# A change to a kernel

A Trainium2 kernel in Tile. Each change is traced through the code before it is run; then its result is given, and at the end why.

## The inputs

From the reference program:

~~~python
D_MODEL = 1024
BATCH = 1
SEQ = 1024
DEPTH = 2
CHUNK = 64
Q_BLOCK = 128
N_MIXERS = 2
ATTN_HEADS = 8
ATTN_HEAD_DIM = D_MODEL // (2 * ATTN_HEADS)
ATTN_V_DIM = 2 * ATTN_HEAD_DIM
ROPE_THETA = 10000.0
LAMBDA_STD = 0.1
D_RNN = D_MODEL
RG_BLOCK = 256
RG_HEADS = D_RNN // RG_BLOCK
CONV_WIDTH = 4
RG_C = 8.0
D_FF = 4 * D_MODEL
NORM_EPS = 1e-6
SUBLN_EPS = 1e-5
kernel_name = "hybrid_diffattn_rglru_streaming"
_first_inputs = setup_inputs
_narrow_inputs = setup_inputs
~~~

The reference program's inputs, by name, type and shape:

~~~text
x: float32 [1, 1024, 1024]
mix_norm_g: float32 [2, 1024]
mlp_norm_g: float32 [2, 1024]
attn_w_qkv: float32 [1, 1024, 3072]
attn_w_o: float32 [1, 1024, 1024]
attn_lq1: float32 [1, 64]
attn_lk1: float32 [1, 64]
attn_lq2: float32 [1, 64]
attn_lk2: float32 [1, 64]
attn_subln_g: float32 [1, 128]
rec_w_x: float32 [1, 1024, 1024]
rec_w_y: float32 [1, 1024, 1024]
rec_conv_w: float32 [1, 4, 1024]
rec_conv_b: float32 [1, 1024]
rec_w_a: float32 [1, 4, 256, 256]
rec_b_a: float32 [1, 1024]
rec_w_i: float32 [1, 4, 256, 256]
rec_b_i: float32 [1, 1024]
rec_lambda: float32 [1, 1024]
rec_w_o: float32 [1, 1024, 1024]
mlp_w1: float32 [2, 1024, 4096]
mlp_w2: float32 [2, 4096, 1024]
final_norm_g: float32 [1024]
~~~

## The kernel

This version passes the check below. Parts that the changes do not touch are left out, as marked.

~~~python
import math
from contextlib import ExitStack
import numpy as np
import concourse.bass as bass
import concourse.tile as tile
from concourse import mybir
from concourse.masks import make_identity
F32 = mybir.dt.float32
F32R = mybir.dt.float32r
AF = mybir.ActivationFunctionType
ALU = mybir.AluOpType
AX = mybir.AxisListType
P = 128
D = 1024
S = 1024
NK = D // P
NT = S // P
H = 8
HD = 64
DFF = 4096
CH = 512
EPS = 1e-6
SUBLN_EPS = 1e-5
LAMBDA_INIT = 0.8 - 0.6 * math.exp(-0.3 * 0)
NEG = -3.0e38
def rope_tables():
    inv = np.float32(1.0) / np.power(10000.0, np.arange(0, HD, 2) / HD).astype(np.float32)
    ang = np.arange(S, dtype=np.float32)[:, None] * inv[None, :]
    cos = np.cos(ang.astype(np.float64)).astype(np.float32).T
    sin = np.sin(ang.astype(np.float64)).astype(np.float32).T
    c = np.concatenate([cos, cos, cos, cos], axis=0)
    s = np.concatenate([-sin, sin, -sin, sin], axis=0)
    return np.ascontiguousarray(c), np.ascontiguousarray(s)
class Trunk:
    def __init__(self, ctx, tc, ins, out):
        self.tc, self.nc, self.ins, self.out = tc, tc.nc, ins, out
        self.const = ctx.enter_context(tc.tile_pool(name="const", bufs=1))
        self.big = ctx.enter_context(tc.tile_pool(name="big", bufs=1))
        self.small = ctx.enter_context(tc.tile_pool(name="small", bufs=4))
        self.ps = ctx.enter_context(tc.tile_pool(name="ps", bufs=1, space=bass.MemoryType.PSUM))
        self.ps1 = ctx.enter_context(tc.tile_pool(name="ps1", bufs=2, space=bass.MemoryType.PSUM))
        self.n = 0
        self.turn = 0
        self.w_lo = None
    def t4(self, name, dt=F32, shape=(P, 1024), tag="T"):
        self.n += 1
        return self.big.tile(list(shape), dt, tag=tag, name=f"{name}_{self.n}", bufs=BUFS[tag])
    def raw(self, src, shape):
        t = self.t4("raw", F32, shape, "R")
        self.nc.sync.dma_start(out=t, in_=src)
# ... lines 51 to 62 stand in the diff
    def split(self, src, shape, name, tag="T", hi_eng=None, lo_eng=None):
        nc = self.nc
        hi = self.t4(name + "h", F32R, shape, tag)
        lo = self.t4(name + "l", F32R, shape, tag)
        if hi_eng is None:
            nc.scalar.activation(out=hi, in_=src, func=AF.Copy)
        else:
            hi_eng.tensor_copy(out=hi, in_=src)
        (lo_eng or nc.vector).tensor_tensor(out=lo, in0=src, in1=hi.bitcast(F32), op=ALU.subtract)
        return hi, lo
    def mm3(self, out, lh, ll, rh, rl, start, stop):
        mm = self.nc.tensor.matmul
        mm(out, lh, rh, start=start, stop=False)
        mm(out, lh, rl, start=False, stop=False)
        mm(out, ll, rh, start=False, stop=stop)
    def w_cols(self, w, c0):
        raw = self.raw(w[:, c0 : c0 + P].rearrange("(k p) m -> p k m", p=P), (P, NK, P))
        return self.split(raw, (P, NK, P), "w", "W", lo_eng=self.w_lo)
    def setup(self):
        nc, ins, c = self.nc, self.ins, self.const
        self.ident = c.tile([P, P], F32, name="ident")
        make_identity(nc, self.ident)
        self.ones = c.tile([P, 1], F32, name="ones")
# ... lines 86 to 88 left out
    def load_columns(self, names, part):
        nc, ins, c = self.nc, self.ins, self.const
        rows = self.t4("rows", F32, (P, P))
        at = 0
        for name in names:
            src = ins[name]
            src = src.rearrange("o a (k p) -> (o a k) p", p=P) if len(src.shape) == 3 else src.rearrange("a (k p) -> (a k) p", p=P)
# ... lines 96 to 99 left out
        ps = self.acc1()
# ... lines 101 to 104 left out
    def vec(self, name, k, n=1):
        part, at = self.col[name]
        return self.cols[part][:, at + k : at + k + n]
    def lambda_full(self):
        nc, ins = self.nc, self.ins
        l4 = self.t4("l4", F32, (P, 4, HD))
        for i, n in enumerate(("attn_lq1", "attn_lk1", "attn_lq2", "attn_lk2")):
            nc.sync.dma_start(out=l4[:, i, :], in_=ins[n].to_broadcast([P, HD]))
        pr = self.t4("lpr", F32, (P, 2, HD))
        nc.vector.tensor_tensor(out=pr, in0=l4[:, 0::2, :], in1=l4[:, 1::2, :], op=ALU.mult)
        sm = self.sm("lsum", 2, 1)
        nc.vector.tensor_reduce(out=sm, in_=pr, axis=AX.X, op=ALU.add)
        base = self.sm("lbase", 2, 1)
        nc.vector.memset(base, math.e)
        ex = self.sm("lexp", 2, 1)
        nc.gpsimd.tensor_tensor(out=ex, in0=base, in1=sm, op=ALU.pow)
        self.neglam = self.const.tile([P, 1], F32, name="neglam")
        nc.vector.scalar_tensor_tensor(out=self.neglam, in0=ex[:, 1:2], scalar=LAMBDA_INIT, in1=ex[:, 0:1],
                                       op0=ALU.subtract, op1=ALU.subtract)
    def rsqrt_small(self, src, scale, eps, w):
        nc = self.nc
        ms = self.sm("ms", w)
        nc.vector.tensor_scalar(out=ms, in0=src, scalar1=scale, scalar2=eps, op0=ALU.mult, op1=ALU.add)
        r = self.sm("rstd", w)
        nc.gpsimd.tensor_tensor(out=r, in0=ms, in1=self.mhalf[:, :w], op=ALU.pow)
        return r
    def load_transpose(self, t):
# ... lines 132 to 141 stand in the diff
        nc.vector.tensor_scalar(out=ms, in0=self.ss[:, t : t + 1], scalar1=1.0 / D, scalar2=EPS, op0=ALU.mult, op1=ALU.add)
        nc.gpsimd.tensor_tensor(out=self.rs[:, t : t + 1], in0=ms, in1=self.mhalf[:, :1], op=ALU.pow)
    def scaled_split(self, src, col, hi, lo):
        nc = self.nc
        nc.scalar.activation(out=hi, in_=src, func=AF.Copy, scale=col)
        nc.vector.scalar_tensor_tensor(out=lo, in0=src, scalar=col, in1=hi.bitcast(F32), op0=ALU.mult, op1=ALU.subtract)
    def norm_begin(self):
        self.new_xg = [None] * NK
        self.ssacc = None
    def norm_block(self, k, x, gname, g0):
        nc = self.nc
        hi, lo = self.t4("xgh", F32R), self.t4("xgl", F32R)
        self.scaled_split(x, self.vec(gname, g0 + k), hi, lo)
        self.new_xg[k] = (hi, lo)
        if self.ssacc is None:
            self.ssacc = self.t4("ssacc")
            nc.scalar.activation(out=self.ssacc, in_=x, func=AF.Square)
        else:
            sq = self.t4("sq")
            nc.scalar.activation(out=sq, in_=x, func=AF.Square)
            nc.vector.tensor_tensor(out=self.ssacc, in0=self.ssacc, in1=sq, op=ALU.add)
    def spread(self, r):
        nc = self.nc
        rb = self.t4("rstdb")
        for half in range(2):
            pb = self.acc1()
            for j in range(4):
                t = half * 4 + j
                nc.tensor.matmul(pb[:, j * P : (j + 1) * P], r[:, t : t + 1].to_broadcast([P, P]), self.ident,
# ... lines 171 to 203 stand in the diff
        self.ss = self.const.tile([P, NT], F32, name="ss0")
        self.rs = self.const.tile([P, NT], F32, name="rs0")
        self.v = []
        for c in range(2):
            parts = []
            if c == 0:
                self.load_transpose(0)
# ... lines 211 to 217 stand in the diff
            for t in range(NT):
                ts = slice(t * P, (t + 1) * P)
                ps = self.acc1()
                for k in range(NK):
                    wh, wl = parts[k // 2]
                    xh, xl = self.xg[k]
                    self.mm3(ps, xh[:, ts], xl[:, ts], wh[:, k % 2, :], wl[:, k % 2, :], k == 0, k == NK - 1)
                if c == 0 and t + 2 < NT:
                    self.load_transpose(t + 2)
                nc.scalar.activation(out=vt[t // 2][:, t % 2, :], in_=ps, func=AF.Copy, scale=self.rs[:, t : t + 1])
            self.v.append(vt)
    def load_rope(self):
        nc = self.nc
        cos, sin = rope_tables()
        self.cos, self.sin = self.t4("cos"), self.t4("sin")
        nc.sync.dma_start(out=self.cos, in_=nc.inline_tensor(cos, name="rope_cos").ap())
        nc.sync.dma_start(out=self.sin, in_=nc.inline_tensor(sin, name="rope_sin").ap())
# ... lines 235 to 276 stand in the diff
        qs, k1, k2 = self.qk[h]
        sums = self.sm("sums", 2)
        nmax = self.sm("nmax", 2)
        p = [self.t4("p"), self.t4("p")]
        cols = slice(i * P, (i + 1) * P)
        def products(c, out):
            rows = slice(c * HD, (c + 1) * HD)
            for c0 in range(0, n, CH):
                c1 = min(n, c0 + CH)
                nc.tensor.matmul(out[:, c0:c1], qs[c][:, cols], k2[c][:, c0:c1], start=True, stop=False)
                nc.tensor.matmul(out[:, c0:c1], qs[c][rows, cols], k1[rows, c0:c1], start=False, stop=True)
        def exps(c, src):
# ... lines 289 to 308 stand in the diff
        nc.vector.scalar_tensor_tensor(out=f, in0=sums[:, 0:1], scalar=r[:, 1:2], in1=self.neglam, op0=ALU.mult, op1=ALU.mult)
        nc.vector.scalar_tensor_tensor(out=p[0][:, :n], in0=p[1][:, :n], scalar=f, in1=p[0][:, :n], op0=ALU.mult, op1=ALU.add)
        return p[0], r
# ... lines 312 to 324 stand in the diff
        v = self.v[h // 4]
        e = slice((h % 4) * P, (h % 4 + 1) * P)
        for j in range(i + 1):
            nc.tensor.matmul(ps[:, :P], aT[:, j * P : (j + 1) * P], v[j // 2][:, j % 2, e], start=(j == 0), stop=(j == i))
# ... lines 329 to 398 stand in the diff
            xt = [self.raw(x[t * P : (t + 1) * P, :], (P, D)) for t in range(half * 4, half * 4 + 4)]
            for k in range(NK):
                ps = self.acc1()
# ... lines 402 to 429 stand in the diff
        nc.vector.tensor_tensor(out=hl, in0=u, in1=hh.bitcast(F32), op=ALU.subtract)
        return hh, hl
    def mlp(self, layer, done, last):
        nc = self.nc
# ... lines 434 to 448 stand in the diff
        if last:
            self.final_group(prev, w2, (NG - 1) * CH)
        else:
            self.out_group(prev, w2, (NG - 1) * CH, done)
    def final_group(self, hs, w, r0):
        nc = self.nc
        gb = self.raw(self.ins["final_norm_g"][None, :].to_broadcast([P, D]), (P, D))
        ws = []
        for f in range(4):
            raw = self.raw(w[r0 + f * P : r0 + (f + 1) * P, :], (P, D))
            ws.append(self.split(raw, (P, D), "w2"))
        def turned(t):
            ps = self.acc2()
            for k in range(NK):
                nc.tensor.transpose(ps[:, k * P : (k + 1) * P], self.x[k][:, t * P : (t + 1) * P], self.ident)
            a = self.t4("xn")
            nc.scalar.activation(out=a, in_=ps, func=AF.Copy)
            return a
        xn = []
        for t in range(NT):
            ts = slice(t * P, (t + 1) * P)
            ps = self.acc2()
            for c in range(2):
                cs = slice(c * CH, (c + 1) * CH)
# ... lines 473 to 478 left out
            sq = self.t4("fsq")
            ss = self.sm("fss", 2)
            for c in range(2):
                cs = slice(c * CH, (c + 1) * CH)
# ... lines 483 to 487 left out
            for c in range(2):
                cs = slice(c * CH, (c + 1) * CH)
                nc.vector.scalar_tensor_tensor(out=xn[t][:, cs], in0=xn[t][:, cs], scalar=r, in1=gb[:, cs], op0=ALU.mult, op1=ALU.mult)
                (nc.sync if c == 0 else nc.scalar).dma_start(out=self.out[0, ts, cs], in_=xn[t][:, cs])
    def rec_constants(self):
# ... lines 493 to 496 left out
        na = self.sm("rc_a", 8, 1)
        nc.vector.tensor_tensor(out=na, in0=lam, in1=neg, op=ALU.min)
        base = self.sm("rc_b", 8, 1)
        nc.vector.memset(base, math.e)
        e = self.sm("rc_e", 8, 1)
        nc.gpsimd.tensor_tensor(out=e, in0=base, in1=na, op=ALU.pow)
        d = self.sm("rc_d", 8, 1)
        nc.vector.tensor_scalar(out=d, in0=e, scalar1=2.0, scalar2=None, op0=ALU.add)
        nc.vector.reciprocal(out=d, in_=d)
        z = self.sm("rc_z", 8, 1)
        nc.vector.tensor_tensor(out=z, in0=e, in1=d, op=ALU.mult)
        z2 = self.sm("rc_z2", 8, 1)
        nc.vector.tensor_tensor(out=z2, in0=z, in1=z, op=ALU.mult)
        s = self.sm("rc_s", 8, 1)
        nc.vector.tensor_scalar(out=s, in0=z2, scalar1=1.0 / 21, scalar2=None, op0=ALU.mult)
        for m in range(19, 1, -2):
            nc.vector.scalar_tensor_tensor(out=s, in0=s, scalar=1.0 / m, in1=z2, op0=ALU.add, op1=ALU.mult)
        nc.vector.scalar_tensor_tensor(out=s, in0=s, scalar=1.0, in1=z, op0=ALU.add, op1=ALU.mult)
        mx = self.sm("rc_m", 8, 1)
# ... lines 516 to 525 stand in the diff
        for i in range(3):
            d = 3 - i
# ... lines 528 to 537 stand in the diff
        nc.gpsimd.tensor_tensor(out=t, in0=t, in1=y, op=ALU.mult)
# ... lines 539 to 590 stand in the diff
            for j in range(2):
                nc.vector.scalar_tensor_tensor(out=hs[j], in0=gates[j], scalar=0.5, in1=hs[j], op0=ALU.mult, op1=ALU.mult)
                prev.append(self.split(hs[j], (P, S), "ys", lo_eng=nc.gpsimd))
        self.out_group(prev, wo, 3 * 256, done)
        self.w_lo = None
    def run(self, ctx):
        nc, tc = self.nc, self.tc
        self.setup()
        self.col, self.cols = {}, []
        self.load_columns(("mix_norm_g",), 0)
        self.load_and_project_v()
        self.load_columns(("mlp_norm_g", "rec_conv_w", "rec_conv_b", "rec_b_a", "rec_b_i", "rec_lambda", "attn_subln_g"), 1)
        self.g08 = self.const.tile([P, 1], F32, name="g08")
        self.nc.vector.tensor_scalar(out=self.g08, in0=self.vec("attn_subln_g", 0), scalar1=1.0 - LAMBDA_INIT,
                                     scalar2=None, op0=ALU.mult)
        self.lambda_full()
        self.load_rope()
        self.rec_constants()
        self.attention()
        wo = self.ins["attn_w_o"][0]
        self.norm_begin()
        self.out_group(self.os, wo, 512, lambda m: self.norm_block(m, self.x[m], "mlp_norm_g", 0))
        def to_rec(m):
            if m == 0:
                self.norm_begin()
            self.norm_block(m, self.x[m], "mix_norm_g", 8)
        self.mlp(0, to_rec, False)
        def to_mlp(m):
            if m == 0:
                self.norm_begin()
# ... lines 621 to 626 stand in the diff
        "rec_lambda", "rec_w_o", "mlp_w1", "mlp_w2", "final_norm_g"]
def build(tc, ins, out):
    with ExitStack() as ctx:
        Trunk(ctx, tc, ins, out).run(ctx)
def kernel(**inputs):
    import concourse.bacc as bacc
    from concourse.bass_utils import run_bass_kernel_spmd
    nc = bacc.Bacc("TRN2", target_bir_lowering=False, num_devices=1, dynamic_dma_scratch_size=1024)
    arrays, ins = {}, {}
    for name in _INS:
        a = np.ascontiguousarray(inputs[name])
        arrays[f"in_{name}_dram"] = a
        ins[name] = nc.dram_tensor(f"in_{name}_dram", a.shape, mybir.dt.from_np(a.dtype), kind="ExternalInput").ap()
    out = nc.dram_tensor("out_dram", (1, S, D), F32, kind="ExternalOutput").ap()
    with tile.TileContext(nc, schedule_with_timeline_sim=True) as tc:
        build(tc, ins, out)
    r = run_bass_kernel_spmd(nc, [arrays], core_ids=[0])
    return r.results[0]["out_dram"]
~~~

## The check

Each version is built for the chip and then run in the instruction-level simulator with its race detector on. The run must end, and the outputs must be finite and agree with the reference within bounds. A version can fail by a data race, a semaphore race, a deadlock, NaN or inf, wrong values, a read of memory that it has not written, or a refusal by the build. The simulator fills memory that was never written with NaN and refuses most reads of bytes that still belong to an earlier tile. Tile gives a tile its slot at its first write; tiles of one tag take their slots in the order in which the code first writes them, while other ready work may be reordered; a deadlock over slots is found when the kernel is built.

## Change 1, to the kernel above

~~~diff
--- before.py
+++ after.py
@@ -51,12 +51,12 @@
         return t
     def sm(self, name, w, bufs=4):
         return self.small.tile([P, w], F32, tag=name, name=name, bufs=bufs)
-    def acc2(self, tag=None):
+    def acc2(self):
         self.n += 1
-        if tag is None:
-            self.turn += 1
-            tag = "SSG"[self.turn % 3]
-        return self.ps.tile([P, 1024], F32, tag=tag, name=f"acc_{self.n}", bufs={"S": 2, "G": 1}[tag])
+        return self.ps.tile([P, 1024], F32, tag="S", name=f"acc_{self.n}", bufs=2)
+    def accg(self):
+        self.n += 1
+        return self.ps.tile([P, 512], F32, tag="G", name=f"acg_{self.n}", bufs=2)
     def acc1(self):
         self.n += 1
         return self.ps1.tile([P, 512], F32, tag="B", name=f"acb_{self.n}")
@@ -132,10 +132,12 @@
         nc = self.nc
         ts = slice(t * P, (t + 1) * P)
         xt = self.raw(self.ins["x"][0][ts, :], (P, D))
-        ps = self.acc2("S")
-        for k in range(NK):
-            nc.tensor.transpose(ps[:, k * P : (k + 1) * P], xt[:, k * P : (k + 1) * P], self.ident)
-            self.scaled_split(ps[:, k * P : (k + 1) * P], self.vec("mix_norm_g", k), self.xg[k][0][:, ts], self.xg[k][1][:, ts])
+        ps = self.acc2()
+        for k0 in range(0, NK, 4):
+            for k in range(k0, k0 + 4):
+                nc.tensor.transpose(ps[:, k * P : (k + 1) * P], xt[:, k * P : (k + 1) * P], self.ident)
+            for k in range(k0, k0 + 4):
+                self.scaled_split(ps[:, k * P : (k + 1) * P], self.vec("mix_norm_g", k), self.xg[k][0][:, ts], self.xg[k][1][:, ts])
         sq = self.t4("xsq")
         nc.scalar.activation(out=sq, in_=xt, func=AF.Square, accum_out=self.ss[:, t : t + 1])
         ms = self.sm("ms", 1)
@@ -171,33 +173,46 @@
                                  start=True, stop=True)
             nc.scalar.activation(out=rb[:, half * CH : (half + 1) * CH], in_=pb, func=AF.Copy)
         return rb
-    def norm_end(self):
-        nc = self.nc
-        ps = self.acc1()
-        for j in range(NT):
-            nc.tensor.matmul(ps[:, j : j + 1], self.ssacc[:, j * P : (j + 1) * P], self.ones, start=True, stop=True)
-        return self.spread(self.rsqrt_small(ps[:, :NT], 1.0 / D, EPS, NT))
-    def gemm_steps(self, ps, wh, wl, xs, sel):
+    def norm_later(self):
+        nc = self.nc
+        ssacc = self.ssacc
+        got = []
+        def get():
+            if not got:
+                ps = self.acc1()
+                for j in range(NT):
+                    nc.tensor.matmul(ps[:, j : j + 1], ssacc[:, j * P : (j + 1) * P], self.ones, start=True, stop=True)
+                got.append(self.spread(self.rsqrt_small(ps[:, :NT], 1.0 / D, EPS, NT)))
+            return got[0]
+        return get
+    def gemm_steps(self, w, xs, sel, evict, tag=None):
+        wh, wl = w
         n = len(xs)
         mm = self.nc.tensor.matmul
-        for k, (xh, xl) in enumerate(xs):
-            a, b = wh[:, k, sel], wl[:, k, sel]
-            for half in range(2):
-                cs = slice(half * CH, (half + 1) * CH)
-                mm(ps[:, cs], a, xh[:, cs], start=(k == 0), stop=False)
-                mm(ps[:, cs], a, xl[:, cs], start=False, stop=False)
-            for half in range(2):
-                cs = slice(half * CH, (half + 1) * CH)
-                mm(ps[:, cs], b, xh[:, cs], start=False, stop=(k == n - 1))
-            yield
-    def gemm_block(self, wh, wl, xs, sel):
-        ps = self.acc2()
-        for _ in self.gemm_steps(ps, wh, wl, xs, sel):
+        if tag is None:
+            self.turn += 1
+            tag = "SSG"[self.turn % 3]
+        if tag == "S":
+            groups = [(self.acc2(), slice(0, S))]
+        else:
+            groups = [(self.accg(), slice(half * CH, (half + 1) * CH)) for half in range(2)]
+        for ps, span in groups:
+            parts = [(slice(c - span.start, c - span.start + CH), slice(c, c + CH)) for c in range(span.start, span.stop, CH)]
+            for k, (xh, xl) in enumerate(xs):
+                a, b = wh[:, k, sel], wl[:, k, sel]
+                for pc, cs in parts:
+                    mm(ps[:, pc], a, xh[:, cs], start=(k == 0), stop=False)
+                    mm(ps[:, pc], a, xl[:, cs], start=False, stop=False)
+                for pc, cs in parts:
+                    mm(ps[:, pc], b, xh[:, cs], start=False, stop=(k == n - 1))
+                if k == n - 1:
+                    evict(span, ps)
+                yield len(parts)
+    def gemm_block(self, w, xs, sel, evict):
+        for _ in self.gemm_steps(w, xs, sel, evict):
             pass
-        return ps
-    def proj_block(self, w, c0):
-        wh, wl = self.w_cols(w, c0)
-        return self.gemm_block(wh, wl, self.xg, slice(0, P))
+    def proj_block(self, w, c0, evict):
+        self.gemm_block(self.w_cols(w, c0), self.xg, slice(0, P), evict)
     def load_and_project_v(self):
         nc, w = self.nc, self.ins["attn_w_qkv"][0]
         self.xg = [(self.t4("xgh", F32R), self.t4("xgl", F32R)) for _ in range(NK)]
@@ -211,7 +226,10 @@
             for k2 in range(NK // 2):
                 raw = self.raw(w[k2 * 256 : (k2 + 1) * 256, 2 * D + c * CH : 2 * D + (c + 1) * CH]
                                .rearrange("(k p) m -> p k m", p=P), (P, 2, CH))
-                parts.append(self.split(raw, (P, 2, CH), "wv"))
+                if c == 0:
+                    parts.append(self.split(raw, (P, 2, CH), "wv", hi_eng=nc.vector, lo_eng=nc.vector if k2 < 2 else nc.gpsimd))
+                else:
+                    parts.append(self.split(raw, (P, 2, CH), "wv", lo_eng=nc.gpsimd))
             if c == 0:
                 self.load_transpose(1)
             vt = [self.t4("v", F32, (P, 2, CH)) for _ in range(NT // 2)]
@@ -235,42 +253,49 @@
         rb = self.spread(self.rs)
         nc.vector.tensor_tensor(out=self.cos, in0=self.cos, in1=rb, op=ALU.mult)
         nc.gpsimd.tensor_tensor(out=self.sin, in0=self.sin, in1=rb, op=ALU.mult)
-    def rope(self, ps, scale, name):
-        nc = self.nc
-        q = self.t4(name)
-        nc.scalar.activation(out=q, in_=ps, func=AF.Copy, scale=scale)
+    def swap_halves(self, q):
         sw = self.t4("sw")
         for d in range(4):
             s = d ^ 1
-            nc.sync.dma_start(out=sw[d * 32 : d * 32 + 32], in_=q[s * 32 : s * 32 + 32])
-        nc.vector.tensor_tensor(out=q, in0=q, in1=self.cos, op=ALU.mult)
+            self.nc.sync.dma_start(out=sw[d * 32 : d * 32 + 32], in_=q[s * 32 : s * 32 + 32])
+        return sw
+    def rope(self, q, sw):
+        nc = self.nc
+        nc.gpsimd.tensor_tensor(out=q, in0=q, in1=self.cos, op=ALU.mult)
         nc.gpsimd.tensor_tensor(out=sw, in0=sw, in1=self.sin, op=ALU.mult)
-        nc.vector.tensor_tensor(out=q, in0=q, in1=sw, op=ALU.add)
-        return q
-    def proj_steps(self, h, tag):
-        nc, w = self.nc, self.ins["attn_w_qkv"][0]
-        lo, hi = slice(0, HD), slice(HD, P)
-        wq = self.w_cols(w, h * P)
-        ps = self.acc2(tag)
-        yield from self.gemm_steps(ps, *wq, self.xg, slice(0, P))
-        q = self.rope(ps, HD ** -0.5, "q")
+        self.later(R1, lambda: nc.vector.tensor_tensor(out=q, in0=q, in1=sw, op=ALU.add))
+    def stack_q(self, q):
+        nc = self.nc
         qs = [self.t4("qs", F32R), self.t4("qs", F32R)]
-        for c in range(2):
-            a, b = (lo, hi) if c == 0 else (hi, lo)
+        for c, (a, b) in enumerate(ROWS):
             nc.vector.tensor_copy(out=qs[c][a], in_=q[a])
-            nc.vector.tensor_tensor(out=qs[c][b], in0=q[a], in1=qs[c][a].bitcast(F32), op=ALU.subtract)
-        wk = self.w_cols(w, D + h * P)
-        ps = self.acc2(tag)
-        yield from self.gemm_steps(ps, *wk, self.xg, slice(0, P))
-        k = self.rope(ps, 1.0, "k")
+        for c, (a, b) in enumerate(ROWS):
+            nc.gpsimd.tensor_tensor(out=qs[c][b], in0=q[a], in1=qs[c][a].bitcast(F32), op=ALU.subtract)
+        return qs
+    def stack_k(self, k):
+        nc = self.nc
         k1 = self.t4("k1", F32R)
         nc.vector.tensor_copy(out=k1, in_=k)
         k2 = [self.t4("k2", F32R), self.t4("k2", F32R)]
-        for c in range(2):
-            a, b = (lo, hi) if c == 0 else (hi, lo)
-            nc.vector.tensor_tensor(out=k2[c][a], in0=k[a], in1=k1[a].bitcast(F32), op=ALU.subtract)
-            nc.scalar.activation(out=k2[c][b], in_=k1[a].bitcast(F32), func=AF.Copy)
-        self.qk[h] = (qs, k1, k2)
+        for c, (a, b) in enumerate(ROWS):
+            nc.vector.tensor_copy(out=k2[c][b], in_=k1[a].bitcast(F32))
+        for c, (a, b) in enumerate(ROWS):
+            nc.gpsimd.tensor_tensor(out=k2[c][a], in0=k[a], in1=k1[a].bitcast(F32), op=ALU.subtract)
+        return k1, k2
+    def proj_steps(self, h, kind, w, tag):
+        t = self.t4(kind)
+        scale = HD ** -0.5 if kind == "q" else 1.0
+        def evict(cs, ps):
+            self.nc.scalar.activation(out=t[:, cs], in_=ps, func=AF.Copy, scale=scale)
+        yield from self.gemm_steps(w, self.xg, slice(0, P), evict, tag)
+        sw = self.swap_halves(t)
+        self.later(R0, lambda: self.rope(t, sw))
+        def stack():
+            if kind == "q":
+                self.qk[h][0] = self.stack_q(t)
+            else:
+                self.qk[h][1:] = self.stack_k(t)
+        self.later(R0 + R1, stack)
     def scores(self, h, i):
         nc = self.nc
         n = (i + 1) * P
@@ -289,20 +314,27 @@
             nc.scalar.activation(out=p[c][:, :n], in_=src, func=AF.Exp, bias=nmax[:, c : c + 1],
                                  accum_out=sums[:, c : c + 1])
         if n <= CH:
-            ps = self.acc2("S").rearrange("p (c n) -> p c n", c=2)
+            ps = self.acc2().rearrange("p (c n) -> p c n", c=2)
             for c in range(2):
                 products(c, ps[:, c, :])
             nc.vector.memset(ps[0:64, :, n - 64 : n], NEG)
             nc.vector.tensor_reduce(out=nmax, in_=ps[:, :, :n], axis=AX.X, op=ALU.max, negate=True)
+            second = lambda: exps(1, ps[:, 1, :n])
+            exps(0, ps[:, 0, :n])
+        else:
+            pss = []
             for c in range(2):
-                exps(c, ps[:, c, :n])
-        else:
-            for c in range(2):
-                ps = self.acc2("S")
+                ps = self.acc2()
                 products(c, ps)
                 nc.vector.memset(ps[0:64, n - 64 : n], NEG)
                 nc.vector.tensor_reduce(out=nmax[:, c : c + 1], in_=ps[:, :n], axis=AX.X, op=ALU.max, negate=True)
-                exps(c, ps[:, :n])
+                pss.append(ps)
+            second = lambda: exps(1, pss[1][:, :n])
+            exps(0, pss[0][:, :n])
+        return p, sums, second
+    def combine(self, i, p, sums):
+        nc = self.nc
+        n = (i + 1) * P
         r = self.sm("rsum", 2, 8)
         nc.vector.reciprocal(out=r, in_=sums)
         f = self.sm("fac", 1)
@@ -312,13 +344,14 @@
     def keys_first(self, i, a):
         nc = self.nc
         aT = self.t4("aT")
+        outs = []
         for j0 in range(0, i + 1, 4):
             j1 = min(i + 1, j0 + 4)
             ps = self.acc1()
             for j in range(j0, j1):
                 nc.tensor.transpose(ps[:, (j - j0) * P : (j - j0 + 1) * P], a[:, j * P : (j + 1) * P], self.ident)
-            nc.scalar.activation(out=aT[:, j0 * P : j1 * P], in_=ps[:, : (j1 - j0) * P], func=AF.Copy)
-        return aT
+            outs.append((aT[:, j0 * P : j1 * P], ps[:, : (j1 - j0) * P]))
+        return aT, outs
     def weighted(self, h, i, aT, r, o4, ss):
         nc = self.nc
         ps = self.acc1()
@@ -329,70 +362,128 @@
         nc.scalar.activation(out=o4[:, i % 4, :], in_=ps[:, :P], func=AF.Copy, scale=r[:, 0:1])
         sq = self.sm("osq", P, 2)
         nc.scalar.activation(out=sq, in_=o4[:, i % 4, :], func=AF.Square, accum_out=ss[:, i % 4 : i % 4 + 1])
-        if i % 4 == 3:
-            r = self.rsqrt_small(ss, 1.0 / P, SUBLN_EPS, 4)
-            nc.gpsimd.tensor_tensor(out=o4, in0=o4, in1=r[:, :, None].to_broadcast([P, 4, P]), op=ALU.mult)
+    def subln(self, o4, ss):
+        r = self.rsqrt_small(ss, 1.0 / P, SUBLN_EPS, 4)
+        self.nc.gpsimd.tensor_tensor(out=o4, in0=o4, in1=r[:, :, None].to_broadcast([P, 4, P]), op=ALU.mult)
     def turn_out(self, g, o4, o):
         nc = self.nc
         ps = self.acc1()
         for j in range(4):
             nc.tensor.transpose(ps[:, j * P : (j + 1) * P], o4[:, j, :], self.ident)
-        nc.scalar.activation(out=o[:, g * CH : (g + 1) * CH], in_=ps, func=AF.Copy, scale=self.g08)
+        cs = slice(g * CH, (g + 1) * CH)
+        if len(o) == 1:
+            nc.scalar.activation(out=o[0][:, cs], in_=ps, func=AF.Copy, scale=self.g08)
+        else:
+            self.scaled_split(ps, self.g08, o[0][:, cs], o[1][:, cs])
+    def later(self, us, fn):
+        if self.slot is None:
+            fn()
+            return
+        s = self.slot
+        while us > 0:
+            us -= 2.8 + 0.65 * (s % NT)
+            s += 1
+        self.tasks.setdefault(s, []).append(fn)
     def attention(self):
-        nc = self.nc
-        self.qk = [None] * H
+        nc, w = self.nc, self.ins["attn_w_qkv"][0]
+        self.qk = [[None, None, None] for _ in range(H)]
         self.w_lo = nc.gpsimd
         o = [None] * H
-        def out_steps():
-            self.os = [self.split(o[h], (P, S), "o", lo_eng=nc.gpsimd) for h in range(4)]
-            yield from self.reload_x_transposed()
-            yield from self.out_steps(self.os, self.ins["attn_w_o"][0], 0, None, "G")
-        for _ in self.proj_steps(0, "S"):
-            pass
-        work = {}
-        LT, LW, LO, LEAD = 2, 3, 5, 6
+        wo = self.ins["attn_w_o"][0]
+        blocks = [(h, kind) for h in range(H) for kind in "qk"]
+        def w_proj(b):
+            h, kind = blocks[b]
+            return self.w_cols(w, (D if kind == "k" else 0) + h * P)
+        def halves(h):
+            return self.split(o[h][0], (P, S), "o", lo_eng=nc.gpsimd)
+        def ahead(steps, at, box, load):
+            for n, step in enumerate(steps):
+                if n == at:
+                    box.append(load())
+                yield step
         def fills():
-            for h in range(1, H):
-                yield from self.proj_steps(h, "G")
-            yield from out_steps()
+            box = [w_proj(2)]
+            first = []
+            for b in range(2, len(blocks)):
+                load = (lambda: w_proj(b + 1)) if b + 1 < len(blocks) else (lambda: self.w_out(wo, 0, 4, 0))
+                yield from ahead(self.proj_steps(*blocks[b], box.pop(0), "G"), 5, box, load)
+            yield from self.reload_x_transposed(lambda: first.append(halves(len(first))) if len(first) < 4 else None)
+            for m in range(NK):
+                at = 3 if m % 2 == 1 and m < NK - 1 else -1
+                wt = box[0] if m % 2 == 0 else box.pop(0)
+                yield from ahead(self.out_block(first, wt, m, m % 2, None, "G"), at, box, lambda: self.w_out(wo, 0, 4, (m + 1) * P))
+        self.slot = None
+        for b in range(2):
+            for _ in self.proj_steps(*blocks[b], w_proj(b), "S"):
+                pass
         fill = fills()
         done = 0
         def fill_to(n):
             nonlocal done
-            while done < n and next(fill, 0) is None:
-                done += 1
-        def run(part):
-            if h < H:
-                f = (3 * i * (i + 11) + part * (2 * i + 12)) / 456
-                fill_to(LEAD + (16 * (h + f) if h + 1 < H else 112 + 48 * f))
-        fill_to(LEAD)
-        for s in range(H * NT + LO):
-            h, i = divmod(s, NT)
-            if h < H:
-                if i == 0:
-                    fill_to(16 * min(h, H - 1))
-                    o[h] = self.t4("o")
-                if i % 4 == 0:
-                    o4 = self.t4("o4", F32, (P, 4, P))
-                    ss = self.sm("oss", 4)
-                work[s] = [h, i, *self.scores(h, i), o4, ss]
-            run(1)
-            if s - LT in work:
-                w = work[s - LT]
-                w[2] = self.keys_first(w[1], w[2])
-            run(2)
-            if s - LW in work:
-                self.weighted(*work[s - LW])
-            if s - LO in work:
-                w = work.pop(s - LO)
-                if w[1] % 4 == 3:
-                    self.turn_out(w[1] // 4, w[4], o[w[0]])
-            run(3)
-        for _ in fill:
-            pass
-        self.os = [self.split(o[h], (P, S), "o", lo_eng=nc.gpsimd) for h in range(4, H)]
+            while done < n:
+                step = next(fill, None)
+                if step is None:
+                    break
+                done += step
+        rate = (FILL_TOTAL - FILL_LEAD - FILL_KEEP) / H
+        fill_to(FILL_LEAD)
+        self.tasks = {}
+        work = {}
+        LW, LO = 3, 5
+        with self.tc.manual_schedule(engines={EPE, EACT, EDVE, EPOOL}):
+            for s in range(H * NT + LO):
+                self.slot = s
+                h, i = divmod(s, NT)
+                def run(part):
+                    f = (3 * i * (i + 11) + part * (2 * i + 12)) / 456
+                    if h < H:
+                        fill_to(FILL_LEAD + rate * (h + f))
+                    else:
+                        fill_to(FILL_TOTAL - FILL_KEEP + FILL_KEEP * (3 * i + part) / (3 * LO))
+                exp2 = None
+                if h < H:
+                    if i == 0:
+                        o[h] = [self.t4("o")] if h < H - 1 else [self.t4("oh", F32R), self.t4("ol", F32R)]
+                    if i % 4 == 0:
+                        o4 = self.t4("o4", F32, (P, 4, P))
+                        ss = self.sm("oss", 4)
+                    p, sums, exp2 = self.scores(h, i)
+                    work[s] = [h, i, p, sums, o4, ss]
+                for fn in self.tasks.pop(s, ()):
+                    fn()
+                assert s not in self.tasks
+                run(1)
+                outs = []
+                if s - 2 in work:
+                    wk = work[s - 2]
+                    wk[2], outs = self.keys_first(wk[1], wk[2])
+                for n, (dst, src) in enumerate(outs):
+                    nc.scalar.activation(out=dst, in_=src, func=AF.Copy)
+                    if n == 0 and exp2:
+                        exp2()
+                        exp2 = None
+                if exp2:
+                    exp2()
+                run(2)
+                if s - LW in work:
+                    wk = work[s - LW]
+                    self.weighted(*wk)
+                    if wk[1] % 4 == 3:
+                        self.later(1, lambda wk=wk: self.subln(wk[4], wk[5]))
+                if s - LO in work:
+                    wk = work.pop(s - LO)
+                    if wk[1] % 4 == 3:
+                        self.turn_out(wk[1] // 4, wk[4], o[wk[0]])
+                run(3)
+                if s in work:
+                    wk = work[s]
+                    wk[2], wk[3] = self.combine(wk[1], wk[2], wk[3])
+            for _ in fill:
+                pass
+        self.slot = None
+        self.os = [halves(h) for h in range(4, H - 1)] + [o[H - 1]]
         self.w_lo = None
-    def reload_x_transposed(self):
+    def reload_x_transposed(self, each):
         nc, x = self.nc, self.ins["x"][0]
         self.x = [self.t4("x") for _ in range(NK)]
         for half in range(2):
@@ -402,28 +493,34 @@
                 for j in range(4):
                     nc.tensor.transpose(ps[:, j * P : (j + 1) * P], xt[j][:, k * P : (k + 1) * P], self.ident)
                 nc.scalar.activation(out=self.x[k][:, half * CH : (half + 1) * CH], in_=ps, func=AF.Copy)
-                yield
-    def out_steps(self, blocks, w, r0, done=None, tag=None):
-        nc = self.nc
+                if k % 4 == 3:
+                    each()
+                yield 0.7
+    def w_out(self, w, r0, nb, c0):
+        width = 1024 // nb
+        raw = self.raw(w[r0 : r0 + nb * P, c0 : c0 + width].rearrange("(k p) m -> p k m", p=P), (P, nb, width))
+        return self.split(raw, (P, nb, width), "wo", "W", lo_eng=self.w_lo)
+    def out_block(self, blocks, wt, m, j, done=None, tag=None):
+        nc = self.nc
+        def evict(cs, ps):
+            nc.vector.tensor_tensor(out=self.x[m][:, cs], in0=self.x[m][:, cs], in1=ps, op=ALU.add)
+        yield from self.gemm_steps(wt, blocks, slice(j * P, (j + 1) * P), evict, tag)
+        if done is not None:
+            done(m)
+    def out_group(self, blocks, w, r0, done=None):
         nb = len(blocks)
-        width = 1024 // nb
-        for c0 in range(0, D, width):
-            raw = self.raw(w[r0 : r0 + nb * P, c0 : c0 + width].rearrange("(k p) m -> p k m", p=P), (P, nb, width))
-            wh, wl = self.split(raw, (P, nb, width), "wo", "W", lo_eng=self.w_lo)
-            for j in range(width // P):
-                m = c0 // P + j
-                ps = self.acc2(tag)
-                yield from self.gemm_steps(ps, wh, wl, blocks, slice(j * P, (j + 1) * P))
-                nc.vector.tensor_tensor(out=self.x[m], in0=self.x[m], in1=ps, op=ALU.add)
-                if done is not None:
-                    done(m)
-    def out_group(self, blocks, w, r0, done=None):
-        for _ in self.out_steps(blocks, w, r0, done):
-            pass
-    def mlp_hidden(self, ps, rb):
+        per = NK // nb
+        for m in range(NK):
+            if m % per == 0:
+                wt = self.w_out(w, r0, nb, m * P)
+            for _ in self.out_block(blocks, wt, m, m % per, done):
+                pass
+    def mlp_hidden(self, w1, c0, rb):
         nc = self.nc
         u = self.t4("u")
-        nc.vector.scalar_tensor_tensor(out=u, in0=ps, scalar=0.0, in1=rb, op0=ALU.max, op1=ALU.mult)
+        def evict(cs, ps):
+            nc.vector.scalar_tensor_tensor(out=u[:, cs], in0=ps, scalar=0.0, in1=rb()[:, cs], op0=ALU.max, op1=ALU.mult)
+        self.proj_block(w1, c0, evict)
         hh, hl = self.t4("hh", F32R), self.t4("hl", F32R)
         nc.scalar.activation(out=hh, in_=u, func=AF.Square)
         nc.gpsimd.tensor_tensor(out=u, in0=u, in1=u, op=ALU.mult)
@@ -434,15 +531,12 @@
         w1, w2 = self.ins["mlp_w1"][layer], self.ins["mlp_w2"][layer]
         NG = DFF // CH
         self.xg = self.new_xg
-        rb = None
+        rb = self.norm_later()
         prev = None
         for g in range(NG):
             hs = []
             for b in range(4):
-                ps = self.proj_block(w1, g * CH + b * P)
-                if rb is None:
-                    rb = self.norm_end()
-                hs.append(self.mlp_hidden(ps, rb))
+                hs.append(self.mlp_hidden(w1, g * CH + b * P, rb))
             if prev is not None:
                 self.out_group(prev, w2, (g - 1) * CH)
             prev = hs
@@ -516,10 +610,14 @@
         nc.vector.tensor_scalar(out=mx, in0=neg, scalar1=0.0, scalar2=4.0, op0=ALU.max, op1=ALU.mult)
         self.sp4 = self.const.tile([P, 8], F32, name="sp4")
         nc.vector.scalar_tensor_tensor(out=self.sp4, in0=s, scalar=8.0, in1=mx, op0=ALU.mult, op1=ALU.add)
-    def conv(self, ps, c, rb):
+        self.nsp8 = self.const.tile([P, 8], F32, name="nsp8")
+        nc.vector.tensor_scalar(out=self.nsp8, in0=self.sp4, scalar1=-2.0, scalar2=None, op0=ALU.mult)
+    def conv(self, wx, c, rb):
         nc = self.nc
         xp = self.t4("xp")
-        nc.vector.tensor_tensor(out=xp, in0=ps, in1=rb, op=ALU.mult)
+        def evict(cs, ps):
+            nc.vector.tensor_tensor(out=xp[:, cs], in0=ps, in1=rb()[:, cs], op=ALU.mult)
+        self.proj_block(wx, c * P, evict)
         xb = self.t4("xb")
         cw = lambda i: self.vec("rec_conv_w", i * 8 + c)
         nc.scalar.activation(out=xb, in_=xp, func=AF.Identity, scale=cw(3), bias=self.vec("rec_conv_b", c))
@@ -528,10 +626,12 @@
             nc.vector.scalar_tensor_tensor(out=xb[:, d:], in0=xp[:, : S - d], scalar=cw(i), in1=xb[:, d:],
                                            op0=ALU.mult, op1=ALU.add)
         return xb, self.split(xb, (P, S), "xb", lo_eng=nc.gpsimd)
-    def gelu2(self, ps, rb):
+    def gelu2(self, wy, c, rb):
         nc = self.nc
         y = self.t4("y")
-        nc.vector.tensor_tensor(out=y, in0=ps, in1=rb, op=ALU.mult)
+        def evict(cs, ps):
+            nc.vector.tensor_tensor(out=y[:, cs], in0=ps, in1=rb()[:, cs], op=ALU.mult)
+        self.proj_block(wy, c * P, evict)
         t = self.t4("gt")
         nc.scalar.activation(out=t, in_=y, func=AF.Square)
         nc.gpsimd.tensor_scalar(out=t, in0=t, scalar1=0.044715, scalar2=1.0, op0=ALU.mult, op1=ALU.add)
@@ -539,52 +639,54 @@
         nc.scalar.activation(out=t, in_=t, func=AF.Tanh, scale=math.sqrt(2.0 / math.pi))
         nc.vector.scalar_tensor_tensor(out=y, in0=t, scalar=1.0, in1=y, op0=ALU.add, op1=ALU.mult)
         return y
-    def lru(self, psr, psi, c, xb):
+    def gate(self, w, g, xs, sel, name, b):
+        nc = self.nc
+        t = self.t4(name)
+        def evict(cs, ps):
+            nc.scalar.activation(out=t[:, cs], in_=ps, func=AF.Sigmoid, bias=b)
+        self.gemm_block((w[0][:, g], w[1][:, g]), xs, sel, evict)
+        return t
+    def lru(self, r, ig, c, xb):
         nc = self.nc
         T = self.t4("T")
-        nc.scalar.activation(out=T, in_=psr, func=AF.Sigmoid, bias=self.vec("rec_b_a", c))
-        ig = self.t4("ig")
-        nc.scalar.activation(out=ig, in_=psi, func=AF.Sigmoid, bias=self.vec("rec_b_i", c))
-        nc.scalar.activation(out=T, in_=T, func=AF.Tanh, scale=self.sp4[:, c : c + 1])
+        nc.scalar.activation(out=T, in_=r, func=AF.Tanh, scale=self.sp4[:, c : c + 1])
+        nc.scalar.activation(out=r, in_=r, func=AF.Exp, scale=self.nsp8[:, c : c + 1])
+        nc.gpsimd.tensor_scalar(out=r, in0=r, scalar1=0.5, scalar2=0.5, op0=ALU.mult, op1=ALU.add)
         w = self.t4("w")
-        nc.gpsimd.tensor_scalar(out=w, in0=T, scalar1=-1.0, scalar2=-1.0, op0=ALU.mult, op1=ALU.add)
-        nc.vector.reciprocal(out=w, in_=w)
-        sq = self.t4("sq2")
-        nc.scalar.activation(out=sq, in_=T, func=AF.Sqrt, scale=4.0)
+        nc.vector.scalar_tensor_tensor(out=w, in0=T, scalar=1.0, in1=r, op0=ALU.add, op1=ALU.mult)
+        nc.vector.scalar_tensor_tensor(out=w, in0=w, scalar=2.0, in1=r, op0=ALU.subtract, op1=ALU.mult)
+        nc.scalar.activation(out=r, in_=T, func=AF.Sqrt, scale=4.0)
         nc.vector.scalar_tensor_tensor(out=T, in0=T, scalar=1.0, in1=w, op0=ALU.subtract, op1=ALU.mult)
         nc.gpsimd.tensor_tensor(out=ig, in0=ig, in1=xb, op=ALU.mult)
-        nc.vector.scalar_tensor_tensor(out=sq, in0=sq, scalar=-1.0, in1=w, op0=ALU.mult, op1=ALU.mult)
-        nc.vector.tensor_tensor(out=sq, in0=sq, in1=ig, op=ALU.mult)
-        nc.vector.tensor_tensor_scan(out=w, data0=T, data1=sq, initial=0.0, op0=ALU.mult, op1=ALU.add)
+        nc.vector.scalar_tensor_tensor(out=r, in0=r, scalar=-1.0, in1=w, op0=ALU.mult, op1=ALU.mult)
+        nc.vector.tensor_tensor(out=r, in0=r, in1=ig, op=ALU.mult)
+        nc.vector.tensor_tensor_scan(out=w, data0=T, data1=r, initial=0.0, op0=ALU.mult, op1=ALU.add)
         return w
     def recurrent(self, done):
         nc, ins = self.nc, self.ins
         wx, wy, wo = ins["rec_w_x"][0], ins["rec_w_y"][0], ins["rec_w_o"][0]
         self.xg = self.new_xg
         self.w_lo = nc.gpsimd
-        rb = None
+        rb = self.norm_later()
         prev = None
         for n in range(4):
             rg = self.t4("raw", F32, (P, 2, 2, 256), "R")
             for gi, g in enumerate(("rec_w_a", "rec_w_i")):
                 nc.sync.dma_start(out=rg[:, gi], in_=ins[g][0, n].rearrange("(k p) m -> p k m", p=P))
-            wgh, wgl = self.split(rg, (P, 2, 2, 256), "wg")
+            wg = self.split(rg, (P, 2, 2, 256), "wg")
             xbs, xss, gates, hs = [], [], [], []
             for j in range(2):
-                c = 2 * n + j
-                ps = self.proj_block(wx, c * P)
-                if rb is None:
-                    rb = self.norm_end()
-                xb, xs = self.conv(ps, c, rb)
+                xb, xs = self.conv(wx, 2 * n + j, rb)
                 xbs.append(xb)
                 xss.append(xs)
-            gates.append(self.gelu2(self.proj_block(wy, 2 * n * P), rb))
+            gates.append(self.gelu2(wy, 2 * n, rb))
             for j in range(2):
+                c = 2 * n + j
                 sel = slice(j * P, (j + 1) * P)
-                psr = self.gemm_block(wgh[:, 0], wgl[:, 0], xss, sel)
-                psi = self.gemm_block(wgh[:, 1], wgl[:, 1], xss, sel)
-                hs.append(self.lru(psr, psi, 2 * n + j, xbs[j]))
-            gates.append(self.gelu2(self.proj_block(wy, (2 * n + 1) * P), rb))
+                r = self.gate(wg, 0, xss, sel, "r", self.vec("rec_b_a", c))
+                ig = self.gate(wg, 1, xss, sel, "ig", self.vec("rec_b_i", c))
+                hs.append(self.lru(r, ig, c, xbs[j]))
+            gates.append(self.gelu2(wy, 2 * n + 1, rb))
             if prev is not None:
                 self.out_group(prev, wo, (n - 1) * 256)
             prev = []
@@ -621,6 +723,10 @@
             self.norm_block(m, self.x[m], "mlp_norm_g", 8)
         self.recurrent(to_mlp)
         self.mlp(1, None, True)
+R0, R1 = 5, 5
+ROWS = ((slice(0, HD), slice(HD, P)), (slice(HD, P), slice(0, HD)))
+EPE, EACT, EDVE, EPOOL = (getattr(mybir.EngineType, e) for e in ("PE", "Activation", "DVE", "Pool"))
+FILL_TOTAL, FILL_LEAD, FILL_KEEP = 299, 18, 16
 BUFS = {"R": 4, "W": 4, "T": 46}
 _INS = ["x", "mix_norm_g", "mlp_norm_g", "attn_w_qkv", "attn_w_o", "attn_lq1", "attn_lk1", "attn_lq2", "attn_lk2",
         "attn_subln_g", "rec_w_x", "rec_w_y", "rec_conv_w", "rec_conv_b", "rec_w_a", "rec_b_a", "rec_w_i", "rec_b_i",
~~~

### Trace

**Step 1. Hunks in order.**
- `acc2` becomes tag "S" only (2 x 4 KiB). `accg` is new: tag "G", 2 x 2 KiB.
- `load_transpose` does four transposes, then four splits.
- `norm_later` defers the rstd. `gemm_steps` allocates PSUM itself and calls `evict`. `gemm_block` and `proj_block` take `evict`.
- The V weight splits move between engines.
- `rope`, `stack_q`, `stack_k` and `proj_steps` are split into pieces passed to `later`, in tag T.
- `scores` returns `second`. `combine`, `keys_first`, `subln` and `turn_out` are separated.
- `attention` gets slots, `tasks`, fill budgets and `manual_schedule`.
- `reload_x_transposed`, `w_out`, `out_block` and `out_group` are rebuilt.
- `mlp_hidden`, `conv`, `gelu2` and `gate` use evict closures, and `lru` takes `r` and `ig`. `nsp8` is a new constant.
- Constants R0, R1, ROWS and FILL_* are added.

**Step 2. PSUM space.** S takes 2 x 2 banks, G 2 x 1 and B 2 x 1, which is 8 banks. That is exactly the 8 banks per partition that the Trainium skill's PSUM page gives. Each matmul writes at most 512 fp32 columns, one bank.

**Step 3. `gemm_steps`.** For "S", span is 0..1024 and parts are (0:512, 0:512) and (512:1024, 512:1024). For "G", the second group has span 512..1024, so pc is 0:512 and cs is 512:1024. k=0 starts each bank once, and the last `b` matmul has stop. `evict(span, ps)` matches widths 1024 or 512. The first start in a bank is followed only by accumulations into that same bank, so no open group is cleared.

**Step 4. `norm_later`.** Can `ssacc` be replaced before it is read? `ssacc = self.ssacc` is bound when `mlp` or `recurrent` begins, and `get()` first runs in the first eviction. `norm_begin` for the next layer comes at the last group. The captured tile is the right one.

**Step 5. `lru` algebra.** With x = sp4·r, T = tanh(x). The Exp has scale -2·sp4, so r becomes 0.5+0.5·exp(-2x) = 1/(1+T). Then w = (T+1)·r ≈ 1 and (w-2)·r = -r, the same -1/(1+T) as before. (T-1)·w = (1-T)/(1+T). `nsp8` is written in `rec_constants`, before `recurrent`. Values agree.

**Step 6. Fill contents.** Do closures capture the wrong `b` or `m`? The load is called inside the same iteration, at step 5 of 16 (or step 3 of 8), so b+1 and m+1 are right. The box and the running block together hold at most two weight pairs, four W slots. The total is 14·16 + 16·0.7 + 8·8 = 299.2 against 299, and `for _ in fill` drains the rest. `each()` fires four times, giving `first` four entries.

**Step 7. When head 1's k block ends.** `fill_to(18)` runs with `slot` None. Block 2 (q of head 1) ends at 16, and its tail code runs on the next `next`, immediately, in the order rope, add, stack. Block 3 (k of head 1) reaches done = 32, and its tail runs when a target exceeds 32. Rate = (299-18-16)/8 = 33.125. Slot 3 part 3: f = (126+54)/456 = 0.395, target 31.08, so done is 32. Slot 4 part 1: f = 200/456 = 0.439, target 32.53. The tail therefore runs in slot 4.

**Step 8. Where its tasks land.** `self.later(R0, lambda: self.rope(t, sw))`: us = 5, slot 4 costs 2.8+2.6 = 5.4, so tasks[5]. `self.later(R0 + R1, stack)`: us = 10, minus 5.4 leaves 4.6, minus slot 5's 6.05 is negative, so tasks[6] = [stack].

In slot 5, `rope` runs two multiplications, then `self.later(R1, lambda: ... op=ALU.add)`. us = 5 minus 6.05 is negative, so it goes to tasks[6], by `append`, giving [stack, add].

**Step 9. Slot 6.** `for fn in self.tasks.pop(s, ()): fn()` calls `stack` first. `stack_k(t)` copies `k1` from `k`, which at that point is k·cos without sw·sin. The `add` is emitted after it and changes a tile that nothing reads again. Is the order accidental to this slot? If rope lands at a, the add lands at the first b whose cost from a reaches 5, so the cost from the origin to b is at least 10. The stack's slot c is the first with cost at least 10, hence c ≤ b. On a tie the stack was appended earlier. The stack precedes the add for every block finished inside the slot loop: k of head 1, and q and k of heads 2 to 7.

**Step 10. Does the framework repair it?** Its dependencies follow emission order: the stack's reads come before the add's write, a write-after-read. No race arises, and every byte was written. Finite but unrotated keys and queries enter `products`.

**Step 11. Presence of operands.** Is `self.qk[1]` filled before `scores(1, 0)` in slot 8? The stack was emitted in slot 6. Later heads finish their k block earlier in the head: head 7 needs f > 0.219. No None is indexed. `assert s not in self.tasks` holds, since any positive delay advances at least one slot.

**Step 12. Slots of T.** Around slot 7 of head 3, xg 16, cos/sin 2, v 8, o 3, stacks 10, q and sw 2, p 3, aT 2 and o4 1 come to about 47 of 46. `exp2` may then wait for the aT of s-3, which PE releases in `weighted`. PE can reach that provided the G slots needed by the intervening fill are free. ACT evictions of that fill follow `exp2`, so a cycle is conceivable, but with two G slots it is not shown.

**Step 13. New Pool operands.** `stack_q` subtracts on gpsimd from q[a] into partitions b, 64 away. All are in SBUF, so the ban on PSUM is respected. The Trainium skill does not say that such an output offset is refused.

**Step 14. Weighing.** The certain fault is the stack taken before the rotary add, for seven of eight heads. It loses the sine term in the scores and is independent of timing. A slot deadlock in tag T is a lesser possibility that would be met earlier, at build. The forecast is a run that ends with finite outputs that disagree with the reference.

Verdict before the run: it gives wrong values (chance of passing: 6 in 100).

### Result

The version deadlocked.

~~~text
DeadlockException: Deadlock detected!
Tile raw_598_3960 (needed by I-3961, InstDMACopy from kernel.py::50) is waiting for a slot of tag 'R' of pool 'big' (bufs=4); all of that tag's slots are held by raw_439_3003, raw_482_3258, raw_518_3477, raw_562_3743.
Tile p_410_2811 (needed by I-2851, InstActivation from kernel.py::314) is waiting for a slot of tag 'T' of pool 'big' (bufs=46); all of that tag's slots are held by aT_416_2844, cos_95_860, k1_333_2343, k1_413_2829, k2_334_2345, k2_335_2346, k2_414_2831, k2_415_2832, k_352_2476, o4_363_2530, o_132_1146, o_199_1551, o_279_2037, p_398_2749, p_409_2810, q_393_2723, qs_295_2112, qs_296_2113, qs_375_2599, qs_376_2600, sin_96_861, sw_392_2718, v_37_191, v_38_192, v_39_193, v_40_194, v_79_619, v_80_620, v_81_621, v_82_622, xgh_11_93, xgh_13_95, xgh_15_97, xgh_17_99, xgh_3_85, xgh_5_87, xgh_7_89, xgh_ [cut]
Tile acc_422_2884 (needed by I-2885, InstMatmult from kernel.py::311) is waiting for a slot of tag 'S' of pool 'ps' (bufs=2); all of that tag's slots are held by acc_412_2819, acc_421_2877.
If the tiles on a line above must be live at the same time, raise bufs= for their tag or give some of them another tag.
  line 747, in kernel: with tile.TileContext(nc, schedule_with_timeline_sim=True) as tc:
~~~

## Trying a fix

All 46 T slots are full, and `p_410` needs one for the second Exp of slot 29 (head 3, i = 5). That Exp frees `acc_412`; `acc_421` has the other S slot, so `acc_422` waits. Among the T holders are `k_352` and its `sw_392`. The projection tail ran in slot 27. R0 = 5 put `rope` at 29, and R0 + R1 = 10 is spent by 4.75 + 5.4, so `stack` is also at 29. `later(R1, ...)` inside `rope` puts the add at 30, behind DVE's memset and reduce of `acc_422`: a cycle. Meanwhile `k1_413`, `k2_414` and `k2_415` were taken early, from a key without its sine term. `raw_598` on R is another stalled request; the T list is cut. A repair must keep the stack behind the add. Chaining inside `rope` serves q and k and keeps both delays.

~~~diff
--- before.py
+++ after.py
@@ -260,9 +260,12 @@
             self.nc.sync.dma_start(out=sw[d * 32 : d * 32 + 32], in_=q[s * 32 : s * 32 + 32])
         return sw
-    def rope(self, q, sw):
+    def rope(self, q, sw, stack):
         nc = self.nc
         nc.gpsimd.tensor_tensor(out=q, in0=q, in1=self.cos, op=ALU.mult)
         nc.gpsimd.tensor_tensor(out=sw, in0=sw, in1=self.sin, op=ALU.mult)
-        self.later(R1, lambda: nc.vector.tensor_tensor(out=q, in0=q, in1=sw, op=ALU.add))
+        def finish():
+            nc.vector.tensor_tensor(out=q, in0=q, in1=sw, op=ALU.add)
+            stack()
+        self.later(R1, finish)
     def stack_q(self, q):
         nc = self.nc
@@ -290,5 +293,4 @@
         yield from self.gemm_steps(w, self.xg, slice(0, P), evict, tag)
         sw = self.swap_halves(t)
-        self.later(R0, lambda: self.rope(t, sw))
         def stack():
             if kind == "q":
@@ -296,5 +298,5 @@
             else:
                 self.qk[h][1:] = self.stack_k(t)
-        self.later(R0 + R1, stack)
+        self.later(R0, lambda: self.rope(t, sw, stack))
     def scores(self, h, i):
         nc = self.nc
~~~

The three k stack tiles are now first written in slot 30, after the add, so slot 29 peaks at 45 T tiles and its second Exp can run. Slot 30 peaks at exactly 46: 29 long-lived, 10 stack tiles, the next q, one o4, three p and two aT. It fits without a spare. Stacks still precede the next head's scores, and now hold rotated values. A miscount there, or a fault in the later layers, is the remaining risk; a pass is likelier. Chance of passing: 77 in 100.

The patched version passed the check.

The run confirms that chaining `stack` behind the add is enough with the counts unchanged; the patched version was not run on a chip. It cures both the deadlock and the unrotated operands, and gives up at most the earlier stacking, here slot 29 instead of 30. DVE already stops at `combine` of slot 29, which reads `sums`, before the memset the cause names. The count of 46 was not measured. The copy to `aT` still precedes `exp2()`.

## Why change 1 failed

The message names the held slots; the rule is that a tile that is still to be read holds its slot, and under the fixed engine orders nothing behind a stalled instruction in an engine's line can free it while that instruction waits.

Two waits complete the cycle. `combine` of the stalled slot needs the sum that the second Exp writes, so DVE stops there, ahead of the queued add. PE stops at the next slot's second score product, which the code places ahead of the transposes and of `weighted`; so neither a probability tile nor the new `aT` can be freed.

The `aT` copy in front of `exp2()` takes one of the contested slots, but the patched version keeps that order and builds. What the patch removes is the early stack, which took three tiles while the pending add still held two.

Before the change no `manual_schedule` fixed the engine orders here, both `exps` ran inside `scores`, before any new `aT`, and `rope` added the sine term before the stacks were written.

On a chip. The build stops while the instructions are being ordered, so no program exists and nothing reaches a chip.

The trace in hindsight. Step 12 went wrong. It reached "about 47 of 46", then closed with "a cycle is conceivable, but with two G slots it is not shown". It examined slot 7 of head 3 and looked at tag G. It never followed tag S: in slot 30, after the stalled slot 29, `products` needs both S tiles, so PE stops before slot 30's transposes and `weighted`. The printed order of `keys_first`, the copy, `exp2()` and `weighted`, with `bufs=2`, shows this.

The arithmetic of steps 7 and 8, repeated for the next head's k block during head 3, leads to i = 5 instead.

Step 9's inversion stands by the code, but it was read only as a fault of values. It is also a fault of space: the new stacks are taken while the unfinished key and its swapped copy are held. The patched version removes the inversion and nothing else. Step 14 ranked the build deadlock, which is met first, below the wrong values.

To carry over. When an instruction that frees a slot is moved behind the first write of another tile, under a fixed per-engine order, count the shared tag in the slots where delayed tasks land. Then follow every engine to its next wait, across all tags. When one task depends on another, chain them, or show that their separate delays always keep the order.
